# A change to a kernel

A Trainium2 kernel in Tile. Each change is traced through the code before it is run; then its result is given, and at the end why.

## The inputs

From the reference program:

~~~python
D_MODEL = 1024
BATCH = 1
SEQ = 1024
DEPTH = 2
CTX_LEN = 256
GRID_W = 64
D_MIX = D_MODEL
W_BR = D_MIX // 4
EPS = 1e-6
RW_HEAD = 64
RW_HEADS = W_BR // RW_HEAD
RW_DECAY_RANK = 64
RW_A_RANK = 64
RW_SHIFT = 3 * W_BR + 2 * RW_DECAY_RANK + 2 * RW_A_RANK
RW_COLS = RW_SHIFT + W_BR
RW_GN_EPS = 64e-5
S5_CH = 16
S5_GROUPS = W_BR // S5_CH
S5_P = 64
S5_COLS = 2 * W_BR
SSD_HEADDIM = 64
SSD_HEADS = W_BR // SSD_HEADDIM
SSD_NGROUPS = 2
SSD_N = 64
SSD_CONV = 5
SSD_CHUNK = 128
SSD_XBC = W_BR + 2 * SSD_NGROUPS * SSD_N
SSD_COLS = SSD_XBC + 2 * SSD_HEADS + W_BR
GLA_HEADS = 4
GLA_DK = (W_BR // 2) // GLA_HEADS
GLA_DV = W_BR // GLA_HEADS
GLA_RANK = 16
GLA_TAU = 16.0
GLA_CHUNK = 64
GLA_COLS = 2 * GLA_HEADS * GLA_DK + W_BR + 2 * GLA_RANK + W_BR
N_IN = RW_COLS + S5_COLS + SSD_COLS + GLA_COLS
kernel_name = 'hybrid_parallel_heads_rwkv7_s5_ssd_gla_dit'
_first_inputs = setup_inputs
_narrow_inputs = setup_inputs
~~~

The reference program's inputs, by name, type and shape:

~~~text
x: float32 [1, 1024, 1024]
c: float32 [1, 1024]
ctx: float32 [1, 256, 1024]
c_ctx: float32 [1024]
ada_w: float32 [2, 1024, 3072]
ada_b: float32 [2, 3072]
norm_pre: float32 [2, 1024]
norm_post: float32 [2, 1024]
w_in: float32 [2, 1024, 3368]
w_out: float32 [2, 1024, 1024]
rw_mu: float32 [2, 1024]
rw_w0: float32 [2, 2, 256]
rw_w2: float32 [2, 2, 64, 256]
rw_a0: float32 [2, 2, 256]
rw_a2: float32 [2, 2, 64, 256]
rw_kk: float32 [2, 256]
rw_ka: float32 [2, 256]
rw_rk: float32 [2, 4, 64]
rw_ln_w: float32 [2, 256]
rw_ln_b: float32 [2, 256]
s5_a_re: float32 [2, 2, 16, 64]
s5_a_im: float32 [2, 2, 16, 64]
s5_log_dt: float32 [2, 2, 16]
s5_b_re: float32 [2, 2, 16, 64, 16]
s5_b_im: float32 [2, 2, 16, 64, 16]
s5_c_re: float32 [2, 2, 16, 16, 64]
s5_c_im: float32 [2, 2, 16, 16, 64]
s5_d: float32 [2, 256]
s5_glu_w: float32 [2, 256, 256]
s5_glu_b: float32 [2, 256]
ssd_conv_w: float32 [2, 5, 512]
ssd_conv_b: float32 [2, 512]
ssd_dt_bias: float32 [2, 2, 4]
ssd_a_log: float32 [2, 2, 4]
ssd_d: float32 [2, 4]
ssd_norm: float32 [2, 256]
gla_g2: float32 [2, 2, 16, 128]
gla_gb: float32 [2, 2, 128]
gla_norm: float32 [2, 256]
~~~

## The kernel

This version passes the check below. Parts that the changes do not touch are left out, as marked.

~~~python
import functools
import itertools
import math
from contextlib import ExitStack
import numpy as np
import concourse.bass as bass
import concourse.tile as tile
from concourse import mybir
F32 = mybir.dt.float32
F32R = mybir.dt.float32r
I32 = mybir.dt.int32
AF = mybir.ActivationFunctionType
OP = mybir.AluOpType
PSUM = bass.MemoryType.PSUM
DRAM = bass.MemoryType.DRAM
L = 2
TX = 1024
TC = 256
NT = TX + TC
D = 1024
KD = D // 128
TS = NT + 8
EPS = 1e-6
GN_EPS = 64e-5
RWC = math.exp(-0.5)
XBLK = [(256, 512), (768, 512), (0, 256)]
BLK = [(0, 256), (256, 512), (768, 512)]
RW0, S50, SD0, GL0 = 0, 1280, 1792, 2568
def _r(a, n):
    return list(range(a, a + n))
CH_TILES = {
# ... lines 32 to 42 left out
TOK_TILES = {
    "gv": _r(GL0 + 256, 256), "gg": _r(GL0 + 544, 256), "sz": _r(SD0 + 520, 256),
}
W_SLOTS = []
# ... lines 47 to 51 left out
W_IDX = {s: i for i, s in enumerate(W_SLOTS)}
PAR = {}
# ... lines 54 to 59 left out
NPAR = _o
MAT = {}
# ... lines 62 to 65 left out
NMAT = _o
# ... lines 67 to 72 left out
CON, ACON, RCON = {}, {}, {}
# ... lines 74 to 80 left out
def width(d):
    return sum(w for _, w in d.values())
def constants():
    cs = [np.zeros((128, width(d)), np.float32) for d in (CON, ACON, RCON)]
    def put(n, a):
        for c, d in zip(cs, (CON, ACON, RCON)):
            if n in d:
                o, w = d[n]
                c[:, o:o + w] = np.asarray(a, np.float32).reshape(128, w)
# ... lines 90 to 118 left out
def _cols(v):
    return np.ascontiguousarray(np.asarray(v).reshape(-1, 128).T)
# ... lines 121 to 142 left out
        def put(n, v):
            o, c = PAR[n]
            par[l][:, o:o + c] = np.asarray(v).reshape(128, c)
# ... lines 146 to 165 left out
        def putm(n, v):
            o, c = MAT[n]
            mat[l][:, o:o + c] = v.reshape(128, c)
# ... lines 169 to 178 left out
        def puts(n, v):
            o, c = S5P[n]
            s5p[l][:v.shape[0], o:o + c] = v.reshape(v.shape[0], c)
# ... lines 182 to 191 left out
PA = dict(pc=2, ps=3, pz=1, pj=2)
PS = dict(px=2, pu=1, p5=1, pi=1, pb=2, ps=1)
PC = dict(pn=2, pj=5)
NT_, NQ_, NH_ = (8,11,6)
ORDER = (3, 2, 4, 1, 0)
SJ = (3,5,6,7,9,10,11)
MO = 'pgsr'
RL = ('sm rp rl hp tp qp|re rx', 're hp tp qp rx|rp sm rl')
CL = ('oy oo ob|oa', 'oa oy oo|ob')
RA = "pvpv"
AA = "ppvv"
EG = dict(bk="aa", ad="pppp", dg="aaaa", bb="pp", b0="p", b1="v", tk="pp", am="p", ar="vp", sp="p", bt="aa")
RN = (3, 2, 10)
NF = 2
WB = (4, 4)
G1 = ("misc gk", "misc gk")
LE = "vvvv"
AL = "hp sm rp tp qp"
class K:
    def __init__(self, nc, tc, A, es):
        self.nc, self.tc, self.A = nc, tc, A
        self.cp = es.enter_context(tc.tile_pool(name="cp", bufs=1))
        self.con = self.cp.tile([128, width(CON)], F32, name="con")
        nc.sync.dma_start(out=self.con, in_=A["con"])
        self.dr = es.enter_context(tc.tile_pool(name="dr", bufs=1, space=DRAM))
        self.yd = [self.dr.tile([D, NT], F32, name=f"yd{l}") for l in range(L)]
        self.hd = self.dr.tile([D, NT], F32, name="hd")
        self.s5t, self.md, self.pars = {}, {}, {}
    def c(self, n):
        if n in CON:
            o, w = CON[n]
            return self.con[:, o:o + w]
        o, w = (RCON if self.rwkv else ACON)[n]
        return self.pcon[:, o:o + w]
    def load_con(self, rwkv):
        self.rwkv = rwkv
        d, n = (RCON, "rcon") if rwkv else (ACON, "acon")
        self.pcon = self.S(n, [128, width(d)])
        self.nc.sync.dma_start(out=self.pcon, in_=self.A[n])
        a, b = (MAT["w2"][0], NMAT) if rwkv else (0, MAT["w2"][0])
        self.mat, self.mat0 = self.S(n + "m", [128, b - a]), a
        self.nc.sync.dma_start(out=self.mat, in_=self.A["mat"][self.l, :, a:b])
    def pools(self, es, nts=0, nq=0, nh=0, left=(), right=(), **psum):
        self.npsum, self.nt, self.nq, self.nh = psum, nts, nq, nh
        pool = lambda n, **kw: es.enter_context(self.tc.tile_pool(name=n, bufs=1, reuse_waits="tile", **kw))
        for side, names in (("left", left), ("right", right)):
            for n in names:
                setattr(self, n, pool(n, side=side))
        self.where = {}
        self.pp = {t: pool("p_" + t, space=PSUM) for t in psum}
    def T(self, name, shape=(128, NT), dt=F32):
        return self.tp.tile(list(shape), dt, name=name, tag="T", bufs=self.nt)
    def Q(self, name, shape=(128, 512), dt=F32):
        return self.qp.tile(list(shape), dt, name=name, tag="Q", bufs=self.nq)
    def H(self, name, shape=(128, 4, 160), dt=F32):
        return self.hp.tile(list(shape), dt, name=name, tag="H", bufs=self.nh)
    def S(self, name, shape, dt=F32, bufs=1):
        return self.sm.tile(list(shape), dt, name=name, tag=name, bufs=bufs)
    def P(self, tag="ps"):
        return self.pp[tag].tile([128, 512], F32, name=tag, tag=tag, bufs=self.npsum[tag])
    def ring(self, name, shape, n):
        ts = [self.Q(name, shape) for _ in range(n)]
        for t in ts:
            self.nc.gpsimd.memset(t, 0.0)
        return itertools.cycle(ts)
    def put(self, out, in_):
        self.nc.scalar.dma_start(out=out, in_=in_)
    def mm(self, out, lhsT, rhs, start=True, stop=True):
        self.nc.tensor.matmul(out, lhsT, rhs, start=start, stop=stop, skip_group_check=True)
    def act(self, out, in_, f, bias=None, scale=None):
        kw = {}
        if bias is not None:
            kw["bias"] = bias
        if scale is not None:
            kw["scale"] = scale
        self.nc.scalar.activation(out=out, in_=in_, func=f, **kw)
    def tt(self, out, a, b, op, e="v"):
        (self.nc.vector if e == "v" else self.nc.gpsimd).tensor_tensor(out, a, b, op)
    def ts(self, out, a, s1, s2, op0, op1, e="v"):
        (self.nc.vector if e == "v" else self.nc.gpsimd).tensor_scalar(out, a, s1, s2, op0, op1)
    def stt(self, out, a, s, b, op0, op1):
        self.nc.vector.scalar_tensor_tensor(out, a, s, b, op0, op1)
    def load_par(self, l):
        self.pars[l] = self.cp.tile([128, NPAR], F32, name="par", tag="par", bufs=2)
        self.nc.sync.dma_start(out=self.pars[l], in_=self.A["par"][l])
    def p(self, n, i=0, w=1, l=None):
        o, c = PAR[n]
        return self.pars[self.l if l is None else l][:, o + i:o + i + w]
    def m(self, n):
        o, c = MAT[n]
        return self.mat[:, o - self.mat0:o - self.mat0 + c]
    def rsqrt(self, tag, in_, scale, eps):
        n, w = in_.shape[1], dict(qn=2, qs=5, qg=20).get(tag, 8)
        x, y, t = [self.cp.tile([128, w], F32, name=tag + v, tag=tag + v, bufs=2)[:, :n] for v in "xyt"]
        self.ts(x, in_, scale, eps, OP.mult, OP.add)
        self.ts(y.bitcast(I32), x.bitcast(I32), -0.5, 1597463007.0, OP.mult, OP.add)
        for _ in range(3):
            self.tt(t, y, y, OP.mult)
            self.stt(t, t, -0.5, x, OP.mult, OP.mult)
            self.stt(y, t, 1.5, y, OP.add, OP.mult)
        return y
    def head_norm(self, tag, ps, sq, scale, eps):
        n = sq.shape[1] // 128
        for j in range(n):
            self.mm(ps[:, 2 * j:2 * j + 2], sq[:, j * 128:(j + 1) * 128], self.c("bones")[:, ::64])
        y = self.rsqrt(tag, ps[:, :2 * n], scale, eps)
        for j in range(n):
            for h in range(2):
                self.mm(ps[64 * h:64 * h + 64, j * 128:(j + 1) * 128], y[:, 2 * j + h:2 * j + h + 1].to_broadcast([128, 64]), self.c("ident"))
    def y_out(self, Y, jobs, row, scale):
        for i in range(2):
            for j0 in range(jobs[0], jobs[-1] + 1, 4):
                js = [j for j in jobs if j0 <= j < j0 + 4]
                ps = self.P()
                for j in js:
                    self.nc.tensor.transpose(ps[:, (j - j0) * 128:(j - j0 + 1) * 128],
                                             Y[j // 5][:, j % 5, i * 128:(i + 1) * 128], self.c("ident"))
                n = 128 * len(js)
                yt = self.Q("yt")
                self.act(yt[:, :n], ps[:, :n], AF.Copy, scale=scale[i])
                self.put(self.yd[self.l][row + i * 128:row + (i + 1) * 128, j0 * 128:j0 * 128 + n], in_=yt[:, :n])
    def gla(self, src, outs):
        nc, c = self.nc, self.c
        t0 = 0 if outs else TC
        misc = src["misc"]
        ngb = self.S("ngb", [128, 2])
        self.ts(ngb, self.p("ggb", 0, 2), -1.0, None, OP.mult, OP.bypass)
        ES = []
        for d in range(2):
            e, s = self.T("g_e"), self.T("g_s")
            for b0, n in BLK:
# ... lines 323 to 325 left out
                self.act(s[:, b0:b0 + n], ps[:, :n], AF.Relu, bias=ngb[:, d:d + 1], scale=-1.0)
            ES.append((e, s))
        for e, s in ES:
            self.act(e, e, AF.Exp, scale=-1.0)
        for e, s in ES:
            self.act(e, e, AF.Ln, bias=c("one"))
            self.tt(s, s, e, OP.add, "p")
        qe, ke = [], []
        gall, gs = self.S("gall", [128, 2, 20, 4]), self.S("g_gs", [128, 2, 20])
        k, q = src["gk"], src["gq"]
        for d in range(2):
# ... lines 337 to 343 left out
            mid, last = (32, 63) if d == 0 else (31, 0)
            cm = self.S("g_cm", [128, 20], bufs=2)
            em = self.S("g_em", [128, 20], bufs=2)
            nc.vector.tensor_copy(cm, c3[:, :, mid])
            self.act(em, cm, AF.Exp, scale=-1.0 / 16)
# ... lines 349 to 351 left out
            self.act(e2, cs, AF.Exp, scale=1.0 / 16)
            g = gs[:, d]
            l3 = e1.rearrange("p (a b) -> p a b", b=64)[:, :, last]
            if d == 0:
                self.tt(g[:, 0:19], l3[:, 0:19], em[:, 1:20], OP.mult)
                nc.vector.tensor_copy(g[:, 19:20], l3[:, 19:20])
            else:
                self.tt(g[:, 0:3], l3[:, 3:0:-1], em[:, 2::-1], OP.mult)
                self.tt(g[:, 3:4], l3[:, 0:1], em[:, 19:20], OP.mult)
                self.tt(g[:, 4:19], l3[:, 19:4:-1], em[:, 18:3:-1], OP.mult)
                nc.vector.tensor_copy(g[:, 19:20], l3[:, 4:5])
            self.tt(gall[:, d], g.unsqueeze(2).to_broadcast([128, 20, 4]),
                    c("bm4").unsqueeze(1).to_broadcast([128, 20, 4]), OP.mult)
            self.tt(e2, k, e2, OP.mult, "p")
            self.stt(e1[:, t0:], q[:, t0:], 32.0 ** -0.5, e1[:, t0:], OP.mult, OP.mult)
            qe.append(e1)
            ke.append(e2)
        V = src["gv"]
        kring = self.ring("g_kp", [128, 2, 2, 128], 2)
        pring = self.ring("g_pa", [128, 4, 128], 2)
        Y = [self.T("g_Y", [128, 5, 256]) for _ in range(2)]
        St = Sp = None
        for s in range(20):
            ch = [s, 3 - s if s < 4 else 23 - s]
            jb = [x // 2 for x in ch]
            if s % 2 == 0:
                kp = next(kring)
                ps = self.P()
                for d in range(2):
                    nc.tensor.transpose(ps[:, d * 128:(d + 1) * 128], ke[d][:, jb[d] * 128:(jb[d] + 1) * 128], c("ident"))
                p3 = ps[:, :256].rearrange("p (a b) -> p a b", a=2)
                nc.scalar.copy(kp[0:64, :, 0, :], p3[0:64])
                nc.vector.tensor_copy(kp[64:128, :, 1, :], p3[64:128])
                first = s == 0 if s < 4 else s < 12
                if first and (outs or s >= 4):
                    for j in (jb if jb[0] != jb[1] else jb[:1]):
                        self.gla_pair(j, qe, ke, next(pring), V, Y)
            if s > 0 and (outs or s >= 4):
                ps = self.P("pc")[:, :256]
                for d in range(2):
                    r = 64 * (ch[d] % 2)
                    self.mm(ps[r:r + 64], qe[d][:, ch[d] * 64:(ch[d] + 1) * 64], St[:, d, :])
                for d in range(2):
                    j, r = jb[d], 64 * (ch[d] % 2)
                    y = Y[j // 5][r:r + 64, j % 5, :]
                    self.tt(y, ps[r:r + 64], y, OP.add)
            if s == 19:
                break
            ps = self.P("pc")[:, :128]
            for d in range(2):
                j, r = jb[d], ch[d] % 2
                for h in range(4):
                    self.mm(ps[32 * h:32 * h + 32, d * 64:(d + 1) * 64], kp[:, d, r, 32 * h:32 * h + 32], V[j // 5][:, j % 5, h * 64:(h + 1) * 64])
            cur = ps.rearrange("p (d v) -> p d v", d=2)
            Sd = self.S("g_Sd", [128, 2, 64], bufs=2)
            if Sp is not None:
                self.tt(Sd, cur, Sp, OP.add)
                cur = Sd
            Sn = self.Q("g_S", [128, 2, 256])
            self.tt(Sn.rearrange("p d (h v) -> p d h v", h=4), cur.unsqueeze(2).to_broadcast([128, 2, 4, 64]),
                    gall[:, :, s, :].unsqueeze(3).to_broadcast([128, 2, 4, 64]), OP.mult)
            self.tt(Sd, cur, gs[:, :, s:s + 1].to_broadcast([128, 2, 64]), OP.mult)
            Sp = Sd
            St = Sn
        jobs = list(range(0 if outs else 2, 10))
        gg = src["gg"]
        for h in range(2):
            a = max(jobs[0] - h * 5, 0)
            n = 5 - a
            y4 = Y[h][:, a:, :].rearrange("p j (h v) -> p (j h) v", h=4)
            sq = self.T("g_sq", [128, 5, 256])
            s4 = sq[:, a:, :].rearrange("p j (h v) -> p (j h) v", h=4)
            self.tt(s4, y4, y4, OP.mult, "p")
            ss = self.S("g_ss", [128, 20], bufs=2)
            nc.vector.tensor_reduce(ss[:, :4 * n], s4, mybir.AxisListType.X, OP.add)
            rs = self.rsqrt("qg", ss[:, :4 * n], 1.0 / 64, EPS)
            self.tt(y4, y4, rs.unsqueeze(2).to_broadcast([128, 4 * n, 64]), OP.mult)
            self.tt(Y[h][:, a:, :], Y[h][:, a:, :], gg[h][:, a:, :], OP.mult, "p")
        self.y_out(Y, jobs, 768, [self.p("glan", i) for i in range(2)])
    def gla_pair(self, j, qe, ke, pa, V, Y):
        nc, c = self.nc, self.c
        pm = []
        halves = [slice(0, 64), slice(64, 128)]
        for d in range(2):
            qb = self.Q("g_qb", [128, 4, 128])
            self.tt(qb, qe[d][:, j * 128:(j + 1) * 128].unsqueeze(1).to_broadcast([128, 4, 128]),
                    c("bm4").unsqueeze(2).to_broadcast([128, 4, 128]), OP.mult, "p")
            ps = self.P()[:, :256]
            for h in halves:
                self.mm(ps[h], ke[d][:, j * 128 + h.start:j * 128 + h.stop], qb[:, :, h])
            z = self.Q("g_P", [128, 4, 64])
            nc.gpsimd.memset(z, 0.0)
            nc.vector.copy_predicated(z, c("gmF" if d == 0 else "gmB").bitcast(I32).unsqueeze(1).to_broadcast([128, 4, 64]),
                                      ps.rearrange("p (a b) -> p a b", b=64))
            pm.append(z)
        for h in halves:
            self.tt(pa[h, :, h], pm[0][h], pm[1][h], OP.add, "p")
        ps = self.P()
        for h in range(4):
            self.mm(ps[:, h * 64:(h + 1) * 64], pa[:, h, :], V[j // 5][:, j % 5, h * 64:(h + 1) * 64])
        nc.scalar.copy(Y[j // 5][:, j % 5, :], ps[:, :256])
    def ssd(self, src, outs):
        nc, c = self.nc, self.c
        jobs = list(range(0 if outs else 2, 10))
        sx = {}
        for i, nm in ((2, "sB"), (3, "sC"), (0, "sx0"), (1, "sx1")):
# ... lines 458 to 466 left out
        x0, x1, B, C = [sx[n] for n in ("sx0", "sx1", "sB", "sC")]
        st = self.Q("s_st")[:, :256]
        nc.sync.dma_start(out=st, in_=self.A["stri"])
        stri = self.S("stri", [128, 2, 128], F32R)
        nc.scalar.copy(stri.rearrange("p d s -> p (d s)"), st)
        ps = self.P()
        misc = src["misc"]
        for j in range(10):
            self.mm(ps[:, j * 8:(j + 1) * 8], misc[:, j * 128:(j + 1) * 128], c("ident")[:, 32:40])
        dt = self.S("s_dt", [128, 10, 8])
        la = self.S("s_la", [128, 10, 8])
        t = self.S("s_t", [128, 10, 8])
        p3 = ps[:, 0:80].rearrange("p (a b) -> p a b", b=8)
        self.tt(dt, p3, self.p("dtb", 0, 8).unsqueeze(1).to_broadcast([128, 10, 8]), OP.add)
        self.act(t, dt, AF.Abs)
        self.act(t, t, AF.Exp, scale=-1.0)
        self.act(t, t, AF.Ln, bias=c("one"))
        self.stt(dt, dt, 0.0, t, OP.max, OP.add)
        ea = self.S("s_ea", [128, 8])
        self.act(ea, self.p("alog", 0, 8), AF.Exp)
        self.stt(la, dt, -1.0, ea.unsqueeze(1).to_broadcast([128, 10, 8]), OP.mult, OP.mult)
        lah, lal = self.S("s_lah", [128, 10, 8], F32R), t
        nc.scalar.copy(lah, la)
        self.tt(lal, la, lah.bitcast(F32), OP.subtract)
        lap = (lah.bitcast(F32), lal)
        ps = self.P()
        pv = ps[:, 0:240].rearrange("p (k d a b) -> p k d a b", k=3, d=2, b=4)
        for d in range(2):
            for kk, m in enumerate((c("tri" + "FB"[d]), stri[:, d].bitcast(F32), c("ones"))):
                self.mm(pv[:, kk, d], m, la[:, :, d * 4:(d + 1) * 4])
        ex = self.S("s_ex", [128, 3, 2, 10, 4])
        self.act(ex.rearrange("p k d a b -> p (k d a b)"), ps[:, 0:240], AF.Exp)
        sw = self.S("s_sw", [128, 2, 10, 4])
        dt2 = dt.rearrange("p a (d b) -> p d a b", d=2)
        self.tt(sw, ex[:, 1], dt2, OP.mult)
        xt = [self.T("s_xt", [128, 5, 256]) for _ in range(2)]
        Bt = self.T("s_Bt", [128, 10, 128])
        for j in range(10):
            ps = self.P()
            for i, t in enumerate((x0, x1, B)):
                nc.tensor.transpose(ps[:, i * 128:(i + 1) * 128], t[:, j * 128:(j + 1) * 128], c("ident"))
            nc.scalar.copy(xt[j // 5][:, j % 5, :], ps[:, 0:256])
            nc.vector.tensor_copy(Bt[:, j, :], ps[:, 256:384])
        Y = [self.T("s_Y", [128, 5, 256]) for _ in range(2)]
        cring = self.ring("s_cp", [128, 2, 128], 2)
        sring = self.ring("s_S", [128, 2, 256], 2)
        dc = self.S("s_dc", [128, 2, 10, 2])
        for g in range(2):
            a, h = slice(64 * g, 64 * g + 64), slice(2 * g, 2 * g + 2)
            nc.scalar.copy(dc[a, 0], ex[a, 2, 0, :, h])
            nc.scalar.copy(dc[a, 1, 0:2], ex[a, 2, 1, 1::-1, h])
            nc.scalar.copy(dc[a, 1, 2:10], ex[a, 2, 1, 9:1:-1, h])
        St = Sp = None
        for s in range(10):
            tl = [s, 1 - s if s < 2 else 11 - s]
            if (s == 0 or 2 <= s < 6) and (outs or s >= 2):
                for j in tl:
                    self.ssd_pair(j, B, C, next(cring), xt, stri, lap, dt, Y)
            if s > 0 and (outs or s >= 2):
                ps = self.P("pc")
                for d in range(2):
                    self.mm(ps[:, d * 256:(d + 1) * 256], C[:, tl[d] * 128:(tl[d] + 1) * 128], St[:, d, :])
                yt = self.Q("s_yt", [128, 2, 256])
                for d in range(2):
                    j = tl[d]
                    y = Y[j // 5][:, j % 5]
                    self.tt(yt[:, d].rearrange("p (h v) -> p h v", h=4), ps[:, d * 256:(d + 1) * 256].rearrange("p (h v) -> p h v", h=4),
                            ex[:, 0, d, j].unsqueeze(2).to_broadcast([128, 4, 64]), OP.mult)
                    self.tt(y, y, yt[:, d], OP.add, "p")
            if s == 9:
                break
            ps = self.P("pc")
            xw = self.Q("s_xw", [128, 2, 4, 64])
            for d in range(2):
                j = tl[d]
                self.tt(xw[:, d], xt[j // 5][:, j % 5, :].rearrange("p (h v) -> p h v", h=4),
                        sw[:, d, j, :].unsqueeze(2).to_broadcast([128, 4, 64]), OP.mult, "p")
                for g in range(2):
                    self.mm(ps[64 * g:64 * g + 64, d * 128:(d + 1) * 128], Bt[:, j, 64 * g:64 * g + 64],
                            xw[:, d, 2 * g:2 * g + 2].rearrange("p a b -> p (a b)"))
            p3 = ps[:, :256].rearrange("p (d h v) -> p d h v", d=2, h=2)
            Sc = self.S("s_Sc", [128, 2, 2, 64], bufs=2)
            if Sp is None:
                nc.vector.tensor_copy(Sc, p3)
            else:
                self.tt(Sc, Sp, dc[:, :, s].unsqueeze(3).to_broadcast([128, 2, 2, 64]), OP.mult)
                self.tt(Sc, p3, Sc, OP.add)
            Sn = next(sring)
            for g in range(2):
                a = slice(64 * g, 64 * g + 64)
                nc.scalar.copy(Sn[a, :, 128 * g:128 * g + 128].rearrange("p d (h v) -> p d h v", h=2), Sc[a])
            St, Sp = Sn, Sc
        sz = src["sz"]
        for h in range(2):
            a = max(jobs[0] - h * 5, 0)
            n = 5 - a
            y = Y[h][:, a:, :]
            self.tt(y, y, sz[h][:, a:, :], OP.mult, "p")
            sq = self.T("s_sq", [128, 5, 256])
            self.tt(sq[:, a:, :], y, y, OP.mult, "p")
            ss = self.S("s_ss", [128, 5], bufs=2)
            nc.vector.tensor_reduce(ss[:, :n], sq[:, a:, :], mybir.AxisListType.X, OP.add)
            rs = self.rsqrt("qs", ss[:, :n], 1.0 / 256, EPS)
            self.tt(y, y, rs.unsqueeze(2).to_broadcast([128, n, 256]), OP.mult)
        self.y_out(Y, jobs, 512, [self.p("ssdn", i) for i in range(2)])
    def ssd_pair(self, j, B, C, cp, xt, stri, lap, dt, Y):
        nc, c = self.nc, self.c
        cj = C[:, j * 128:(j + 1) * 128]
        nc.scalar.copy(cp[0:64, 0, :], cj[0:64])
        nc.scalar.copy(cp[64:128, 1, :], cj[64:128])
        pc = self.P()
        self.mm(pc[:, :256], B[:, j * 128:(j + 1) * 128], cp.rearrange("p g t -> p (g t)"))
        ps = self.P()
        for d in range(2):
            tri = c("tri" + "FB"[d]).unsqueeze(1).to_broadcast([128, 4, 128])
            for i, v in enumerate(lap):
                t = self.Q("s_ls", [128, 4, 128], F32R)
                self.tt(t, tri, v[:, j, d * 4:(d + 1) * 4].unsqueeze(2).to_broadcast([128, 4, 128]), OP.mult, LE[2 * d + i])
                self.mm(ps, stri[:, d], t.rearrange("p h t -> p (h t)"), d + i == 0, d + i == 2)
        sg = self.Q("s_sg", [128, 4, 128])
        self.act(sg.rearrange("p a b -> p (a b)"), ps, AF.Exp)
        dm = self.Q("s_dm", [128, 4, 128])
        for h in range(4):
            self.act(dm[:, h], c("triB"), AF.Copy, scale=dt[:, j, 4 + h:5 + h])
            self.stt(dm[:, h], c("triF"), dt[:, j, h:h + 1], dm[:, h], OP.mult, OP.add)
        cb = pc[:, :256].rearrange("p (g t) -> p g t", g=2).unsqueeze(2).to_broadcast([128, 2, 2, 128])
        g4 = lambda t: t.rearrange("p (g r) t -> p g r t", g=2)
        self.tt(g4(dm), cb, g4(dm), OP.mult)
        self.tt(sg, sg, dm, OP.mult, "p")
        xj = xt[j // 5][:, j % 5, :]
        ps = pc[:, 256:]
        for h in range(4):
            self.mm(ps[:, h * 64:(h + 1) * 64], sg[:, h, :], xj[:, h * 64:(h + 1) * 64])
        y = Y[j // 5][:, j % 5]
        h4 = lambda t: t.rearrange("p (h v) -> p h v", h=4)
        self.tt(h4(y), h4(xj), self.p("ssdd", 0, 4).unsqueeze(2).to_broadcast([128, 4, 64]), OP.mult, "p")
        self.tt(y, ps, y, OP.add)
    def cmul(self, o_r, o_i, a_r, a_i, b_r, b_i, tmp, e="vv", conj=False):
        self.tt(o_r, a_r, b_r, OP.mult, e[0])
        self.tt(tmp[0], a_i, b_i, OP.mult, e[0])
        self.tt(o_r, o_r, tmp[0], OP.add if conj else OP.subtract, e[0])
        self.tt(o_i, a_i, b_r, OP.mult, e[1])
        self.tt(tmp[-1], a_r, b_i, OP.mult, e[1])
        self.tt(o_i, o_i, tmp[-1], OP.subtract if conj else OP.add, e[1])
    def s5_prep(self, l):
# ... lines 612 to 616 left out
        def par(n):
            o, w = S5P[n]
            return z0[:, NT - cut + o:][:, :w] if o < cut else z2[:, NT - NS5P + o:][:, :w]
        at = {id(z): 0 for z in (z0, z1, z2)}
        def sm(z, *shape):
            n = math.prod(shape)
            o = at[id(z)]
            at[id(z)] = o + n
            v = z[:, o:o + n]
            return v if len(shape) == 1 else v.rearrange("p (a b) -> p a b", b=shape[1])
        dt, x, y, n_, r, si, sh, ex, th, s2, co, em1, mk, t0, t1 = [sm(z0, 16) for _ in range(15)]
# ... lines 628 to 686 left out
        def gb(a):
            return a.unsqueeze(2).to_broadcast([128, 16, 16])
# ... lines 689 to 711 left out
        st = [self.dr.tile([128, 8, 640], F32, name=f"s5t{l}{q}") for q in range(4)]
        kd = [self.dr.tile([16, 4, 272], F32, name=f"s5k{l}{q}") for q in range(4)]
        md = [self.dr.tile([8, 16, 4, 128], F32, name=f"s5m{l}{q}") for q in range(4)]
        self.s5t[l] = (st, md)
        for q in range(4):
            gs = slice(q * 4, q * 4 + 4)
            def put(i, t):
                f = t.rearrange("p a b -> p (a b)")
                nc.sync.dma_start(out=st[q][:, i, :f.shape[1]], in_=f)
# ... lines 721 to 723 left out
            W = [self.H(f"z_w{i}", sh4) for i in range(2)]
# ... lines 725 to 729 left out
                    nc.tensor.transpose(ps[:, g * 128:(g + 1) * 128], W[i][:, g].rearrange("p s c -> p (s c)"), c("ident"))
# ... lines 731 to 733 left out
            O = [self.H(f"z_o{i}", sh4) for i in range(2)]
# ... lines 735 to 783 left out
    def s5_jobs(self, outs):
# ... lines 785 to 789 left out
        yq = [self.dr.tile([8, 16, 8, 160], F32, name=f"yq{l}{hh}") for hh in range(2)]
        y = []
        def quarter(q):
            self.s5_quarter(self.fd[f"u{q // 2}"], q, st[q], md[q], yq[q // 2], c0, nk)
        def gelu(hh):
            yp = self.T("z_yp", [128, 8, 160])
            for g in range(8):
                nc.sync.dma_start(out=yp[g * 16:(g + 1) * 16, :, c0:], in_=yq[hh][:, :, g, c0:].rearrange("t c k -> c t k"))
            y.append(self.T("z_yy"))
            self.act(y[-1].rearrange("p (k t) -> p k t", t=8)[:, c0:], yp[:, :, c0:].rearrange("p t k -> p k t"), AF.Gelu_apprx_tanh)
# ... lines 800 to 816 left out
        jobs = {}
        P = functools.partial
        for at, f in zip(SJ, (P(quarter, 0), P(quarter, 1), P(gelu, 0), P(quarter, 2), P(quarter, 3), P(gelu, 1), gate)):
            jobs.setdefault(at, []).append(f)
        return jobs
    def s5_quarter(self, ud, q, st, md, yq, c0, nk):
        nc = self.nc
        g0 = q % 2 * 4
        def get(i, w=160):
            t = self.H("z_st", [128, 4, w])
            nc.sync.dma_start(out=t.rearrange("p a b -> p (a b)"), in_=st[:, i, :4 * w])
            return t
# ... lines 829 to 831 left out
        B = []
        for i in range(2):
            W = get(i, 128)
# ... lines 835 to 854 left out
        Z = [t0, B[1]]
# ... lines 856 to 863 left out
        X = []
# ... lines 865 to 872 left out
        M = self.H("z_M", [128, 4, 128])
        nc.sync.dma_start(out=M, in_=md.rearrange("s c g f -> (s c) g f"))
        O = [get(2 + i, 128) for i in range(2)]
# ... lines 876 to 886 left out
    def R(self, name, shape, bufs=1, dt=F32):
        return self.rpool(name).tile(list(shape), dt, name=name, tag=name, bufs=bufs)
    def rpool(self, name):
        return getattr(self, self.where.get(name, "rp"))
    def rzero(self, name, shape, n):
        if name not in self.rz:
            pool = self.rpool(name)
            ts = [pool.tile(list(shape), F32, name=f"{name}{i}", tag=f"{name}{i}", bufs=1) for i in range(n)]
            for t in ts:
                self.nc.gpsimd.memset(t, 0.0)
            self.rz[name] = itertools.cycle(ts)
        return next(self.rz[name])
    def copy(self, e, o, i):
        if e == "p":
            self.pcopy(o, i)
        else:
            (self.nc.scalar.copy if e == "a" else self.nc.vector.tensor_copy)(o, i)
    def pcopy(self, o, i):
        self.ts(o, i, 1.0, 0.0, OP.mult, OP.add, "p")
    def rm_put(self, i, t, a=0, b=NT):
        self.nc.sync.dma_start(out=self.rm[a // 128:b // 128, :, i, :].rearrange("k p t -> p k t"),
                               in_=t.rearrange("p (k t) -> p k t", t=128))
    def rw_proj(self, n, hi, lo, outs):
# ... lines 910 to 912 left out
        W = self.weights(n)
# ... lines 914 to 956 left out
            def norm():
                ps = self.P("pj")[:, :m]
                self.head_norm("qk", ps, sq, 1.0, EPS)
                self.stt(sq, o, self.kkh[:, hp:hp + 1], ps, OP.mult, OP.mult)
                self.rm_put(RM[n] + 2, sq, b0, b0 + m)
            self.lates.append(norm)
    def late(self):
        for f in self.lates:
            f()
        self.lates.clear()
    def rw(self, outs, side={}):
# ... lines 968 to 981 left out
        self.ks, self.yt = {}, {}
        S = None
        Ws = [dict(w=w, bi=[w, 1 - w if w < 2 else 11 - w], need=outs or w >= 2) for w in range(10)]
        for i in range(10 + 4):
            with ExitStack() as es:
                for st in ORDER:
                    k = i - st
                    if 0 <= k < 10:
                        W = Ws[k]
# ... lines 991 to 998 left out
                        elif st == 3:
                            S = self.rw_chain(W, S)
# ... lines 1001 to 1006 left out
    def rw_first(self, W, d):
        b = W["bi"][d]
        other = b if d == 1 else (1 - b if b < 2 else 11 - b)
        return other > W["w"]
    def rw_elem(self, W):
        nc, c = self.nc, self.c
        bi, sc, need = W["bi"], self.rsc, W["need"]
        X = []
# ... lines 1015 to 1041 left out
        PM = self.R("r_PM", [128, 2, 4], 4)
# ... lines 1043 to 1046 left out
        AR = self.R("r_AR", [128, 2, 2, 2, 2, 64], 4)
        BK = self.R("r_BK", [128, 4, 2, 2, 64], 1)
# ... lines 1049 to 1072 left out
    def rw_pair(self, W):
        nc, c = self.nc, self.c
        AR, BK, PM = W["AR"], W["BK"], W["PM"]
        A = self.R("r_A", [128, 2, 4, 2, 128], 3)
# ... lines 1077 to 1100 left out
                nc.tensor.transpose(ps[:, u * 128:(u + 1) * 128], BK[:, u, s].rearrange("p k t -> p (k t)"), c("ident"))
            self.copy(EG["bt"][s], Bt[:, s].rearrange("p u f -> p (u f)"), ps)
        A8 = A.rearrange("p s u h f -> p (s u) h f")
        AD = self.R("r_Ad", [128, 8, 32], 1)
# ... lines 1105 to 1109 left out
    def rw_inv(self, W):
# ... lines 1111 to 1117 left out
        N = Nt.rearrange("p (b f) -> p b f", b=2)[:, :, :512].rearrange("p b (i j) -> p b i j", j=32)
        X = Xt.rearrange("p (b f) -> p b f", b=2)[:, :, :128].rearrange("p b (i r) -> p b i r", r=8)
# ... lines 1120 to 1126 left out
        DT = self.R("r_DT", [128, 32, 8], 2)
        nc.vector.transpose(DT.rearrange("p (r d) u -> p r (d u)", d=4), Xt[:, :256].rearrange("p (i r) -> p r i", r=8))
        DN = self.R("r_DN", [128, 8, 32], 2)
        nc.vector.transpose(DN, DT.rearrange("p c u -> p u c"))
        qs = [slice(32 * q, 32 * q + 32) for q in range(4)]
        ps = self.P("pi")[:, :256].rearrange("p (u c) -> p u c", c=32)
# ... lines 1133 to 1137 left out
        ps = self.P("pi")[:, :256].rearrange("p (u c) -> p u c", c=32)
# ... lines 1139 to 1142 left out
        DN = self.R("r_DN", [128, 8, 32], 2)
        nc.vector.transpose(DN, DT.rearrange("p c u -> p u c"))
        TT = self.rzero("r_TT", [128, 8, 64], 2)
# ... lines 1146 to 1152 left out
        ps = self.P("pi")[:, :256].rearrange("p (u c) -> p u c", c=32)
# ... lines 1154 to 1158 left out
        ps = self.P("pi")[:, :256].rearrange("p (u c) -> p u c", c=32)
# ... lines 1160 to 1165 left out
    def rw_vals(self, W):
        nc, c = self.nc, self.c
        UV = self.rzero("r_UV", [128, 2, 4, 128], 1)
        ps = self.P("pi")
# ... lines 1170 to 1177 left out
                nc.tensor.transpose(ps[:, (d * 2 + hp) * 128:(d * 2 + hp + 1) * 128], v[:, hp], c("ident"))
# ... lines 1179 to 1182 left out
    def rw_chain(self, W, S):
# ... lines 1184 to 1189 left out
        for s in range(2):
            last = w == 9 and s == 1
            X = self.P("px").rearrange("p (u f) -> p u f", u=4)
# ... lines 1193 to 1230 left out
            S = Sn
# ... lines 1232 to 1236 left out
        b, first, yw = min(bi), self.rw_first(W, 0), W["yw"]
        ps = self.P().rearrange("p (s a d t) -> p s a d t", s=2, a=2, d=2)
# ... lines 1239 to 1262 left out
        ps = self.P()
# ... lines 1264 to 1266 left out
        ps = self.P()
# ... lines 1268 to 1271 left out
        ps = self.P()
# ... lines 1273 to 1280 left out
    def ada_in(self):
        self.sc = self.cp.tile([128, 16], F32, name="a_c", tag="a_c", bufs=1)
        self.nc.sync.dma_start(out=self.sc, in_=self.A["cT"])
        self.act(self.sc, self.sc, AF.Silu)
    def adas(self, l):
        for a in ((l, 1), (l + 1, 0), (l + 1, 1)):
            yield from self.ada(*a)
    def ada(self, l, part, bank="pz", ring=("a_w", 2)):
        nc, sc = self.nc, self.sc
        nn, nt = (2, 2) if part == 0 else (1, 4)
        md = self.cp.tile([128, nn, 8, 2], F32, name=f"md{part}", tag=f"md{part}", bufs=2)
# ... lines 1292 to 1345 left out
    def norm(self, sqs, tag):
        ps = self.P(tag)
        for j in range(2):
            for q, s in enumerate(sqs):
                self.mm(ps[:, j:j + 1], s[:, j * 128:(j + 1) * 128], self.c("ones")[:, 0:1], q == 0, q == len(sqs) - 1)
        y = self.rsqrt("qn", ps[:, :2], 1.0 / D, EPS)
        ps = ps[:, 256:]
        for j in range(2):
            self.mm(ps[:, j * 128:(j + 1) * 128], y[:, j:j + 1].to_broadcast([128, 128]), self.c("ident"))
        return ps
    def split(self, stage, name, shape, bufs, src, e="v"):
        hi, lo = [self.R(name + s, shape, bufs, F32R) for s in "hl"]
        n = shape[1] // 512
        for i in range(n):
            v = slice(i * 512, (i + 1) * 512)
            w = self.R(stage, [128, 512], 2)
            self.nc.sync.dma_start(out=w, in_=src[:, v])
            self.nc.scalar.copy(hi[:, v], w)
            self.tt(lo[:, v], w, hi[:, v].bitcast(F32), OP.subtract, e)
        return hi, lo
    def wload(self, name, half):
        return [self.split("i_w", "i_w", [128, 512], WB[self.l], self.A["win"][self.l, W_IDX[(name, half)], :, g * 512:(g + 1) * 512]) for g in range(2)]
    def weights(self, name):
        return [[w.rearrange("p (k m) -> p k m", k=4) for w in x] for x in self.wload(name, 0)]
    def proj_ps(self, ws, hi, lo, n):
        ps = self.P("pj")[:, :n]
        i = 0
        for g in range(2):
            for q, x in ((0, hi), (0, lo), (1, hi)):
                for k in range(4 * g, 4 * g + 4):
                    self.mm(ps, ws[g][q][:, k % 4], x[:, k], i == 0, i == 3 * KD - 1)
                    i += 1
        return ps
    def proj(self, names, hi, lo, t0=0):
        nc, l = self.nc, self.l
        names = names.split()
        W = [self.weights(name) for name in names]
        for name in names:
            if name in ("u0", "u1"):
                self.fd[name] = self.dr.tile([8, 16, 8, 160], F32, name=f"f_{name}{l}")
            elif not name.startswith("rwg"):
                self.fd[name] = self.dr.tile([128, NT], F32, name=f"f_{name}{l}")
# ... lines 1388 to 1407 left out
    def proj_tok(self, name, hi, lo, j0=0):
# ... lines 1409 to 1412 left out
        fd = self.fd[name] = self.dr.tile([10, 128, 256], F32, name=f"f_{name}{self.l}")
# ... lines 1414 to 1446 left out
    def out_proj(self, l, h, dst, hi=None, lo=None):
# ... lines 1448 to 1450 left out
        W = []
# ... lines 1452 to 1506 left out
    def hn_tiles(self, es, side):
        hn = es.enter_context(self.tc.tile_pool(name="hn", bufs=1, side=side, reuse_waits="tile"))
        return [[hn.tile([128, KD, n], F32R, name=f"{s}{b}", tag=f"{s}{b}", bufs=1) for b, (_, n) in enumerate(BLK)] for s in ("hi", "lo")]
    def project(self, l, hi, lo, h):
        outs = l == 0
        t0 = 0 if outs else TC
        self.l, self.fd, self.lates = l, {}, []
        self.rm = self.dr.tile([10, 128, 12, 128], F32, name=f"rm{l}")
# ... lines 1515 to 1534 left out
            def gla():
                if G1[l] == "misc gk":
                    self.proj("gq", hi, lo, t0)
                self.proj_tok("gv", hi, lo)
                self.proj_tok("gg", hi, lo, t0 // 128)
                self.gla(Lazy(self, t0), outs)
            def ssd():
                for n in ("sB", "sC", "sx0", "sx1"):
                    self.proj(n, hi, lo)
                self.proj_tok("sz", hi, lo, t0 // 128)
                self.ssd(Lazy(self, t0), outs)
            def rw():
                for n in ("k0", "k1", "wl", "al", "r0", "r1", "v0", "v1"):
                    self.rw_proj(n, hi, lo, outs)
                    next(pieces, None)
# ... lines 1550 to 1558 left out
RM = {n: i for i, n in enumerate(("k0", "k1", "kk0", "kk1", "wl", "al", "r0", "r1", "v0", "v1", "rwg0", "rwg1"))}
class Lazy:
    def __init__(self, k, t0):
        self.k, self.t0, self.got = k, t0, {}
    def __getitem__(self, n):
        if n not in self.got:
            self.got[n] = self.k.load(n, self.t0 if n in ("gq", "gg", "sz") else 0)
        return self.got[n]
# ... lines 1567 to 1586 left out
def kernel(**inputs):
    import concourse.bacc as bacc
    from concourse.bass_utils import run_bass_kernel_spmd
    a = prep(inputs)
    nc = bacc.Bacc("TRN2", target_bir_lowering=False, num_devices=1)
    A = {n: nc.dram_tensor("in_" + n, v.shape, mybir.dt.from_np(v.dtype), kind="ExternalInput").ap() for n, v in a.items()}
    out = nc.dram_tensor("out_0", [D, TX], F32, kind="ExternalOutput").ap()
    with tile.TileContext(nc, schedule_with_timeline_sim=True) as tc:
        body(nc, tc, A, out)
    r = run_bass_kernel_spmd(nc, [{"in_" + n: v for n, v in a.items()}], core_ids=[0])
    return np.ascontiguousarray(r.results[0]["out_0"].T).reshape(1, TX, D)
~~~

## The check

Each version is built for the chip and then run in the instruction-level simulator with its race detector on. The run must end, and the outputs must be finite and agree with the reference within bounds. A version can fail by a data race, a semaphore race, a deadlock, NaN or inf, wrong values, a read of memory that it has not written, or a refusal by the build. The simulator fills memory that was never written with NaN and refuses most reads of bytes that still belong to an earlier tile. Tile gives a tile its slot at its first write; tiles of one tag take their slots in the order in which the code first writes them, while other ready work may be reordered; a deadlock over slots is found when the kernel is built.

## Change 1, to the kernel above

~~~diff
--- before.py
+++ after.py
@@ -331,7 +331,7 @@
             self.act(e, e, AF.Ln, bias=c("one"))
             self.tt(s, s, e, OP.add, "p")
         qe, ke = [], []
-        gall, gs = self.S("gall", [128, 2, 20, 4]), self.S("g_gs", [128, 2, 20])
+        gs = self.S("g_gs", [128, 2, 20])
         k, q = src["gk"], src["gq"]
         for d in range(2):
             e, cs = ES[d]
@@ -354,14 +354,11 @@
             l3 = e1.rearrange("p (a b) -> p a b", b=64)[:, :, last]
             if d == 0:
                 self.tt(g[:, 0:19], l3[:, 0:19], em[:, 1:20], OP.mult)
-                nc.vector.tensor_copy(g[:, 19:20], l3[:, 19:20])
             else:
                 self.tt(g[:, 0:3], l3[:, 3:0:-1], em[:, 2::-1], OP.mult)
                 self.tt(g[:, 3:4], l3[:, 0:1], em[:, 19:20], OP.mult)
                 self.tt(g[:, 4:19], l3[:, 19:4:-1], em[:, 18:3:-1], OP.mult)
-                nc.vector.tensor_copy(g[:, 19:20], l3[:, 4:5])
-            self.tt(gall[:, d], g.unsqueeze(2).to_broadcast([128, 20, 4]),
-                    c("bm4").unsqueeze(1).to_broadcast([128, 20, 4]), OP.mult)
+            nc.vector.memset(g[:, 19:20], 0.0)
             self.tt(e2, k, e2, OP.mult, "p")
             self.stt(e1[:, t0:], q[:, t0:], 32.0 ** -0.5, e1[:, t0:], OP.mult, OP.mult)
             qe.append(e1)
@@ -369,50 +366,35 @@
         V = src["gv"]
         kring = self.ring("g_kp", [128, 2, 2, 128], 2)
         pring = self.ring("g_pa", [128, 4, 128], 2)
-        Y = [self.T("g_Y", [128, 5, 256]) for _ in range(2)]
-        St = Sp = None
-        for s in range(20):
-            ch = [s, 3 - s if s < 4 else 23 - s]
-            jb = [x // 2 for x in ch]
-            if s % 2 == 0:
-                kp = next(kring)
-                ps = self.P()
-                for d in range(2):
-                    nc.tensor.transpose(ps[:, d * 128:(d + 1) * 128], ke[d][:, jb[d] * 128:(jb[d] + 1) * 128], c("ident"))
-                p3 = ps[:, :256].rearrange("p (a b) -> p a b", a=2)
-                nc.scalar.copy(kp[0:64, :, 0, :], p3[0:64])
-                nc.vector.tensor_copy(kp[64:128, :, 1, :], p3[64:128])
-                first = s == 0 if s < 4 else s < 12
-                if first and (outs or s >= 4):
-                    for j in (jb if jb[0] != jb[1] else jb[:1]):
-                        self.gla_pair(j, qe, ke, next(pring), V, Y)
-            if s > 0 and (outs or s >= 4):
-                ps = self.P("pc")[:, :256]
-                for d in range(2):
-                    r = 64 * (ch[d] % 2)
-                    self.mm(ps[r:r + 64], qe[d][:, ch[d] * 64:(ch[d] + 1) * 64], St[:, d, :])
-                for d in range(2):
-                    j, r = jb[d], 64 * (ch[d] % 2)
-                    y = Y[j // 5][r:r + 64, j % 5, :]
-                    self.tt(y, ps[r:r + 64], y, OP.add)
-            if s == 19:
-                break
-            ps = self.P("pc")[:, :128]
+        St = [self.T("g_St", [128, 10, 2, 64]) for _ in range(2)]
+        step = lambda d, ch: ch if d == 0 else 3 - ch if ch < 4 else 23 - ch
+        for j in range(10):
+            ps = self.P()[:, :256]
             for d in range(2):
-                j, r = jb[d], ch[d] % 2
+                nc.tensor.transpose(ps[:, d * 128:(d + 1) * 128], ke[d][:, j * 128:(j + 1) * 128], c("ident"))
+            kp = next(kring)
+            p3 = ps.rearrange("p (a b) -> p a b", a=2)
+            nc.scalar.copy(kp[0:64, :, 0, :], p3[0:64])
+            nc.vector.tensor_copy(kp[64:128, :, 1, :], p3[64:128])
+            ps = self.P("pc")[:, :256].rearrange("p (d r v) -> p d r v", d=2, r=2)
+            for d in range(2):
                 for h in range(4):
-                    self.mm(ps[32 * h:32 * h + 32, d * 64:(d + 1) * 64], kp[:, d, r, 32 * h:32 * h + 32], V[j // 5][:, j % 5, h * 64:(h + 1) * 64])
-            cur = ps.rearrange("p (d v) -> p d v", d=2)
-            Sd = self.S("g_Sd", [128, 2, 64], bufs=2)
-            if Sp is not None:
-                self.tt(Sd, cur, Sp, OP.add)
-                cur = Sd
-            Sn = self.Q("g_S", [128, 2, 256])
-            self.tt(Sn.rearrange("p d (h v) -> p d h v", h=4), cur.unsqueeze(2).to_broadcast([128, 2, 4, 64]),
-                    gall[:, :, s, :].unsqueeze(3).to_broadcast([128, 2, 4, 64]), OP.mult)
-            self.tt(Sd, cur, gs[:, :, s:s + 1].to_broadcast([128, 2, 64]), OP.mult)
-            Sp = Sd
-            St = Sn
+                    for r in range(2):
+                        self.mm(ps[32 * h:32 * h + 32, d, r], kp[:, d, r, 32 * h:32 * h + 32], V[j // 5][:, j % 5, h * 64:(h + 1) * 64])
+            for d in range(2):
+                a = step(d, 2 * j)
+                b = a % 10
+                sl = slice(b, b + 2) if d == 0 else slice(b, b - 2 if b > 1 else None, -1)
+                o = St[a // 10][:, sl, d]
+                (nc.scalar.copy if d else nc.vector.tensor_copy)(o, ps[:, d])
+        for t in range(19):
+            o = St[t // 10][:, t % 10]
+            if t:
+                self.tt(o, o, St[(t - 1) // 10][:, (t - 1) % 10], OP.add)
+            self.tt(o, o, gs[:, :, t:t + 1].to_broadcast([128, 2, 64]), OP.mult)
+        Y = V
+        for j in range(0 if outs else 2, 10):
+            self.gla_pair(j, qe, ke, next(pring), Y, St, step)
         jobs = list(range(0 if outs else 2, 10))
         gg = src["gg"]
         for h in range(2):
@@ -428,17 +410,17 @@
             self.tt(y4, y4, rs.unsqueeze(2).to_broadcast([128, 4 * n, 64]), OP.mult)
             self.tt(Y[h][:, a:, :], Y[h][:, a:, :], gg[h][:, a:, :], OP.mult, "p")
         self.y_out(Y, jobs, 768, [self.p("glan", i) for i in range(2)])
-    def gla_pair(self, j, qe, ke, pa, V, Y):
+    def gla_pair(self, j, qe, ke, pa, Y, St, step):
         nc, c = self.nc, self.c
-        pm = []
+        pm, qb = [], []
         halves = [slice(0, 64), slice(64, 128)]
         for d in range(2):
-            qb = self.Q("g_qb", [128, 4, 128])
-            self.tt(qb, qe[d][:, j * 128:(j + 1) * 128].unsqueeze(1).to_broadcast([128, 4, 128]),
+            qb.append(self.Q("g_qb", [128, 4, 128]))
+            self.tt(qb[d], qe[d][:, j * 128:(j + 1) * 128].unsqueeze(1).to_broadcast([128, 4, 128]),
                     c("bm4").unsqueeze(2).to_broadcast([128, 4, 128]), OP.mult, "p")
             ps = self.P()[:, :256]
             for h in halves:
-                self.mm(ps[h], ke[d][:, j * 128 + h.start:j * 128 + h.stop], qb[:, :, h])
+                self.mm(ps[h], ke[d][:, j * 128 + h.start:j * 128 + h.stop], qb[d][:, :, h])
             z = self.Q("g_P", [128, 4, 64])
             nc.gpsimd.memset(z, 0.0)
             nc.vector.copy_predicated(z, c("gmF" if d == 0 else "gmB").bitcast(I32).unsqueeze(1).to_broadcast([128, 4, 64]),
@@ -446,10 +428,18 @@
             pm.append(z)
         for h in halves:
             self.tt(pa[h, :, h], pm[0][h], pm[1][h], OP.add, "p")
-        ps = self.P()
+        ps = self.P("pc")
+        y = Y[j // 5][:, j % 5]
         for h in range(4):
-            self.mm(ps[:, h * 64:(h + 1) * 64], pa[:, h, :], V[j // 5][:, j % 5, h * 64:(h + 1) * 64])
-        nc.scalar.copy(Y[j // 5][:, j % 5, :], ps[:, :256])
+            self.mm(ps[:, h * 64:(h + 1) * 64], pa[:, h, :], y[:, h * 64:(h + 1) * 64], h == 0, False)
+        for d in range(2):
+            for r in range(2):
+                ch = 2 * j + r
+                t = step(d, ch) - 1
+                if t >= 0:
+                    for h in range(4):
+                        self.mm(ps[64 * r:64 * r + 64, h * 64:(h + 1) * 64], qb[d][:, h, 64 * r:64 * r + 64], St[t // 10][:, t % 10, d], False, d == 1)
+        nc.scalar.copy(y, ps[:, :256])
     def ssd(self, src, outs):
         nc, c = self.nc, self.c
         jobs = list(range(0 if outs else 2, 10))
@@ -507,55 +497,48 @@
                 nc.tensor.transpose(ps[:, i * 128:(i + 1) * 128], t[:, j * 128:(j + 1) * 128], c("ident"))
             nc.scalar.copy(xt[j // 5][:, j % 5, :], ps[:, 0:256])
             nc.vector.tensor_copy(Bt[:, j, :], ps[:, 256:384])
-        Y = [self.T("s_Y", [128, 5, 256]) for _ in range(2)]
+        Y = xt
         cring = self.ring("s_cp", [128, 2, 128], 2)
-        sring = self.ring("s_S", [128, 2, 256], 2)
         dc = self.S("s_dc", [128, 2, 10, 2])
         for g in range(2):
             a, h = slice(64 * g, 64 * g + 64), slice(2 * g, 2 * g + 2)
             nc.scalar.copy(dc[a, 0], ex[a, 2, 0, :, h])
             nc.scalar.copy(dc[a, 1, 0:2], ex[a, 2, 1, 1::-1, h])
             nc.scalar.copy(dc[a, 1, 2:10], ex[a, 2, 1, 9:1:-1, h])
-        St = Sp = None
-        for s in range(10):
-            tl = [s, 1 - s if s < 2 else 11 - s]
-            if (s == 0 or 2 <= s < 6) and (outs or s >= 2):
-                for j in tl:
-                    self.ssd_pair(j, B, C, next(cring), xt, stri, lap, dt, Y)
-            if s > 0 and (outs or s >= 2):
-                ps = self.P("pc")
-                for d in range(2):
-                    self.mm(ps[:, d * 256:(d + 1) * 256], C[:, tl[d] * 128:(tl[d] + 1) * 128], St[:, d, :])
-                yt = self.Q("s_yt", [128, 2, 256])
-                for d in range(2):
-                    j = tl[d]
-                    y = Y[j // 5][:, j % 5]
-                    self.tt(yt[:, d].rearrange("p (h v) -> p h v", h=4), ps[:, d * 256:(d + 1) * 256].rearrange("p (h v) -> p h v", h=4),
-                            ex[:, 0, d, j].unsqueeze(2).to_broadcast([128, 4, 64]), OP.mult)
-                    self.tt(y, y, yt[:, d], OP.add, "p")
-            if s == 9:
-                break
+        step = lambda d, j: j if d == 0 else 1 - j if j < 2 else 11 - j
+        St = [self.T("s_St", [128, 5, 2, 2, 64]) for _ in range(2)]
+        for j in range(10):
             ps = self.P("pc")
             xw = self.Q("s_xw", [128, 2, 4, 64])
             for d in range(2):
-                j = tl[d]
                 self.tt(xw[:, d], xt[j // 5][:, j % 5, :].rearrange("p (h v) -> p h v", h=4),
                         sw[:, d, j, :].unsqueeze(2).to_broadcast([128, 4, 64]), OP.mult, "p")
                 for g in range(2):
                     self.mm(ps[64 * g:64 * g + 64, d * 128:(d + 1) * 128], Bt[:, j, 64 * g:64 * g + 64],
                             xw[:, d, 2 * g:2 * g + 2].rearrange("p a b -> p (a b)"))
-            p3 = ps[:, :256].rearrange("p (d h v) -> p d h v", d=2, h=2)
-            Sc = self.S("s_Sc", [128, 2, 2, 64], bufs=2)
-            if Sp is None:
-                nc.vector.tensor_copy(Sc, p3)
-            else:
-                self.tt(Sc, Sp, dc[:, :, s].unsqueeze(3).to_broadcast([128, 2, 2, 64]), OP.mult)
-                self.tt(Sc, p3, Sc, OP.add)
-            Sn = next(sring)
-            for g in range(2):
-                a = slice(64 * g, 64 * g + 64)
-                nc.scalar.copy(Sn[a, :, 128 * g:128 * g + 128].rearrange("p d (h v) -> p d h v", h=2), Sc[a])
-            St, Sp = Sn, Sc
+            for d in range(2):
+                t = step(d, j)
+                (nc.scalar.copy if d else nc.vector.tensor_copy)(St[t // 5][:, t % 5, d].rearrange("p h v -> p (h v)"), ps[:, d * 128:(d + 1) * 128])
+        for t in range(1, 9):
+            o, i = [St[u // 5][:, u % 5] for u in (t, t - 1)]
+            m = self.S("s_Sm", [128, 2, 2, 64], bufs=2)
+            self.tt(m, i, dc[:, :, t].unsqueeze(3).to_broadcast([128, 2, 2, 64]), OP.mult)
+            self.tt(o, o, m, OP.add)
+        for j in jobs:
+            cp = next(cring)
+            self.ssd_pair(j, B, C, cp, xt, stri, lap, dt, Y)
+            ds = [d for d in range(2) if step(d, j) > 0]
+            ps = self.P("pc")
+            for d in ds:
+                for g in range(2):
+                    self.mm(ps[:, d * 256 + g * 128:d * 256 + g * 128 + 128], cp[:, g], St[(step(d, j) - 1) // 5][:, (step(d, j) - 1) % 5, d].rearrange("p h v -> p (h v)"))
+            yt = self.Q("s_yt", [128, 2, 4, 64])
+            a, b = ds[0], ds[-1] + 1
+            self.tt(yt[:, a:b], ps.rearrange("p (d h v) -> p d h v", d=2, h=4)[:, a:b],
+                    ex[:, 0, a:b, j].unsqueeze(3).to_broadcast([128, b - a, 4, 64]), OP.mult)
+            y = Y[j // 5][:, j % 5]
+            for d in ds:
+                self.tt(y, y, yt[:, d].rearrange("p h v -> p (h v)"), OP.add, "p")
         sz = src["sz"]
         for h in range(2):
             a = max(jobs[0] - h * 5, 0)
~~~

### Trace

1. Hunks in order.
- `gla` head: drops `gall`.
- `gs` tail: column 19 becomes a DVE `memset`.
- `gla` loop: new T tiles `g_St` ×2, banks "ps" and "pc", `kring`, a scan over `t`, `Y = V`.
- `gla_pair` first part: `qb` kept per `d` (tag Q).
- `gla_pair` last part: one "pc" bank accumulates `pa·y` and `qb·St`, then a copy onto `y`.
- `ssd`: `Y = xt`, `sring` dropped, T tiles `s_St` ×2, `s_Sm`, scan, `cp[:, g]` as lhsT, `s_yt` reshaped.

2. Slots. Does `g_St` overrun tag T (`NT_` = 8)? The assignment of `e1` and `e2`, and `load`, are left out. The printed live set was qe 2 + ke 2 + V 2 + `g_Y` 2 = 8. It is now qe 2 + ke 2 + V 2 + `g_St` 2 = 8, each St 10·2·64 = 1280 floats, the same as `g_Y`. `gg` and `g_sq` follow after qe, ke and St are released by the last pair. In `ssd`: B, C, xt 2, Bt, St 2 = 7, each St 5·2·2·64 = 1280. Tag Q in `gla_pair`: kring 2 + pring 2 + qb 2 + z 2 = 8 against `NQ_` = 11. One "pc" tile is needed at a time out of 2. `s_Sm` has the shape and bufs of the removed `s_Sc`, and `gall` and `g_Sd` go, so space shrinks.

3. GLA `step`. The old backward map was `ch = 3 - s if s < 4 else 23 - s`, which is its own inverse, so `step(1, ch)` gives s. Writes into St:
- d=0: a = 2j, `slice(b, b + 2)`, j=0 steps 0,1; j=5 St[1] 0,1 = steps 10,11; j=9 steps 18,19.
- d=1, j=0: a=3, `slice(3, 1, -1)` = 3,2; chunk 1 has step 2.
- j=1: a=1, `slice(1, None, -1)` = 1,0.
- j=2: a=19, St[1] 9,8 = steps 19,18; chunk 5 has step 18.
- j=6: a=11, St[1] 1,0 = steps 11,10.
- j=7: a=9, St[0] 9,8. j=9: a=5, steps 5,4.

No pair crosses the tile boundary, and all 20 steps × 2 directions are written before the scan reads them. `o` and `ps[:, d]` are both [128,2,64].

4. Is the reversed destination legal on ScalarE? It is a later-dim step of −128 elements inside the row of 1280. The Trainium skill, "SBUF — State Buffer", says later dims are element steps copied as written into a 16-bit field, and −128 fits. It reports a backward step measured only for VectorE reads and does not say more for a ScalarE write. Addresses: b=1 gives offsets 192..255 then 64..127; b=9 gives 1216..1279 then 1088..1151. All are in bounds. A small doubt about the builder remains.

5. K·V bank. `ps[32*h:32*h+32, d, r]` takes 16 matmuls, each start and stop, so none depends on a written-bit. `kp[:, d, r]` has its other half zero from the `ring` memset, and the copies write only `[0:64, :, 0]` and `[64:128, :, 1]`. The DVE copy (d=0) and ACT copy (d=1) now read one bank in the same quadrants. Both are accesses of one pool tile, and Tile serializes two engines on a bank within a tensor, so no collision arises.

6. GLA scan. Old: `cur = KV(s) + Sp`, `Sd = cur * gs[s]`. New: t=0 multiplies only; t=10 adds St[0][:, 9] into St[1][:, 0] and multiplies by `gs[:, :, 10:11]`; t=18 is last. This is the same recurrence. Column 19 of `gs` is never read, so the zero has no effect. Both DVE inputs start at partition 0, and Tile places the same-engine waits.

7. `gla_pair` accumulation. Do h=1..3 with start False add onto stale data? The h=0 matmul has start True and M=128. The Trainium skill, "PSUM — Partial Sum Buffer", says this clears the bits of the whole bank on the quadrants written, and later groups on disjoint columns then overwrite. So columns 64..255 overwrite and set their bits. The `qb·St` matmuls pass `False` for start and add. No second start touches this bank before `nc.scalar.copy(y, ps[:, :256])`. All operands have K=128, so only one row tile is used, and matmuls complete in program order.

For j=1, chunk 3 has t = −1 and is skipped, so partitions 64–127 never see stop. That page says the last flag has no effect and that a synchronised mid-group read is allowed; `mm` passes `skip_group_check=True`.

8. GLA values. Old: unmasked `qe` × state masked by `bm4`. New: `qb[d][:, h, 64r:64r+64]` masked by `bm4` × the unmasked state [128,64] gives the same head-h sum. Skips: (d=0, ch 0) and (d=1, ch 3), the old s=0. The largest t is 18 (d=0 ch 19, d=1 ch 4), which has been scanned. With `outs` false, j=2..9 covers chunks 4..19, columns from 256, which is where `e1[:, t0:]` was scaled.

9. `Y = V`. Is V overwritten before its last read? All K·V reads of V come earlier in the code. In the pair, the four `pa·y` matmuls read `y` and the copy writes it after the bank is complete. Each j touches only its own slice, and Tile orders write after read. The norm reads `Y[h][:, a:]`, exactly the jobs rewritten.

10. SSD state. `step(1, j)`: 0→1, 1→0, 2→9, 9→2, the inverse of `tl`. With d=0 the identity, all ten steps of both directions are written, each [128,128]. The scan `m = i*dc[t]`, `o += m` for t=1..8 equals the old `Sc = Sp*dc[s] + p3`; t=5 reads St[0][:, 4] and writes St[1][:, 0]. The largest read index is 9−1 = 8.

11. SSD output. `cp[:, g]` is C with the other group's 64 rows zero (ring memset, copies in `ssd_pair`). Times St[.., d] as [128,128], it lands at columns d·256 + g·128, head 2g+h, the old block-diagonal layout. j=0: ds=[1], a=1, b=2; j=1: ds=[0]; otherwise both. Only written PSUM columns and written `yt[:, d]` are read. `ex[:, 0, a:b, j]` is [128,b−a,4], broadcast to three free dims, with one PSUM input on DVE. The "p" adds touch SBUF only. `cp` is reused two jobs later under Tile's write-after-read wait.

12. `Y = xt`. In `ssd_pair`, `xj` and `y` are now the same bytes. The `sg·xj` matmuls precede `self.tt(h4(y), h4(xj), ...)` in the code, so the GpSimd write waits for them. The overlap is exact and elementwise. All `xw` reads of xt belong to the earlier loop. Then `self.tt(y, ps, y, OP.add)` adds the intra-chunk part.

13. Weighing. Indices, slot counts, written-bits and both aliasings close. The riskiest new access is the start-False overwrite in the reused "pc" bank, closed by `h == 0` on the 128-partition first matmul. The backward ScalarE destination of step 4 stays in bounds and is the remaining doubt. The version should pass.

Verdict before the run: it passes the check (chance of passing: 82 in 100).

### Result

The version passed the check. It also gave the right result on a Trainium2 chip.

## Why change 1 passed

A near version failed with a data race:

~~~text
PsumBankConflict: PSUM bank conflict (core 0): PE WRITE(pc_2217) and the earlier PE WRITE(pc_2217) both use PSUM bank 0, partitions 0-31, and nothing orders them: the earlier instruction is PE instruction #1077 and engine PE is only synchronized with PE instructions through #1069. PSUM collision: two Tensor Engine matmuls from different row tiles (stationary operands at SBUF partitions 0 and 64, tiling mode 64x32) write the same PSUM bank quadrant (partitions 0-31 and 0-31) without ordering. The PE array runs different row tiles of one tiling mode concurrently; on trn2 this is NRT error 1004 (PSUM_COLLISION) at 4 or more fp32 columns per matmul and silently wrong sums at 1-2 columns.
[cut]
~~~

From that version to this one (the hunks that bear on the fault; 4 others are left out):

~~~diff
--- before.py
+++ after.py
@@ -365,4 +365,5 @@
             ke.append(e2)
         V = src["gv"]
+        kring = self.ring("g_kp", [128, 2, 2, 128], 2)
         pring = self.ring("g_pa", [128, 4, 128], 2)
         St = [self.T("g_St", [128, 10, 2, 64]) for _ in range(2)]
@@ -372,12 +373,13 @@
             for d in range(2):
                 nc.tensor.transpose(ps[:, d * 128:(d + 1) * 128], ke[d][:, j * 128:(j + 1) * 128], c("ident"))
-            kt = self.Q("g_kt", [128, 2, 128])
-            nc.scalar.copy(kt.rearrange("p d f -> p (d f)"), ps)
+            kp = next(kring)
+            p3 = ps.rearrange("p (a b) -> p a b", a=2)
+            nc.scalar.copy(kp[0:64, :, 0, :], p3[0:64])
+            nc.vector.tensor_copy(kp[64:128, :, 1, :], p3[64:128])
             ps = self.P("pc")[:, :256].rearrange("p (d r v) -> p d r v", d=2, r=2)
             for d in range(2):
                 for h in range(4):
                     for r in range(2):
-                        q = slice(64 * r, 64 * r + 64)
-                        self.mm(ps[32 * h:32 * h + 32, d, r], kt[q, d, 32 * h:32 * h + 32], V[j // 5][q, j % 5, h * 64:(h + 1) * 64])
+                        self.mm(ps[32 * h:32 * h + 32, d, r], kp[:, d, r, 32 * h:32 * h + 32], V[j // 5][:, j % 5, h * 64:(h + 1) * 64])
             for d in range(2):
                 a = step(d, 2 * j)
~~~

The weakest place is the K·V loop of `gla`. There 16 matmuls write one "pc" bank, and r=0 and r=1 share the quadrant `ps[32 * h:32 * h + 32, d, r]`.

The rule comes from the Trainium skill, "PSUM — Partial Sum Buffer": different row tiles must not access one bank at once, and software has to order them. The message agrees with it.

The near version sliced `kt[q, d, 32 * h:32 * h + 32]` and V with `q = slice(64 * r, 64 * r + 64)`. That gives 64 contraction rows, 32 output partitions and stationary operands at partitions 0 and 64, which is the message's "tiling mode 64x32". The pair on `pc_2217`, partitions 0-31, is likely h=0 with r=0 and r=1; the message names no source line. Each matmul writes 64 columns, above the message's threshold of 4 for error 1004. That version on a chip: not run.

The passing version keeps the same destination but reads `kp[:, d, r, 32 * h:32 * h + 32]` and `V[j // 5][:, j % 5, ...]` over all 128 partitions, so one row tile is used. The chunk is selected by zeros: `ring` clears `g_kp`, and only `kp[0:64, :, 0, :]` and `kp[64:128, :, 1, :]` are rewritten. Different h write different quadrants.

The trace in hindsight. The forecast was right, but the deciding check was only partly made. Step 5 noted the zero half of `kp` and tested written-bits and the DVE/ACT reads, yet never asked about row tiles in that bank. Step 7 applied "only one row tile" to `gla_pair` alone. Step 13 ranked `h == 0` riskiest; that line changed alone: not run.

Step 2 rested on left-out lines: the tags of `e1`, `e2` and loaded tiles, and whether `NT_` = 8 and `NQ_` = 11 apply in this phase. The build passing settles it. The backward ScalarE destination doubted in step 4 is settled for this kernel by the build and the correct chip result.

To carry over. When a change makes several matmuls write one PSUM bank and quadrant, check the start partition and row count of each one's operands. Slices starting at 0 and 64 are different row tiles and can collide, while zero-padded 128-partition operands stay in one row tile.
